# A change to a kernel

A Trainium2 kernel in raw Bass. Each change is traced through the code before it is run; then its result is given, and at the end why.

## The inputs

From the reference program:

~~~python
D_MODEL = 1024
BATCH = 1
SEQ = 512
DEPTH = 2
GRID_W = 64
CTX_LEN = 256
EPS = 1e-6
ROPE_THETA = 10000.0
Q_BLOCK = 128
A_HEADS = 8
A_NOPE = 64
A_ROPE = 32
A_V = 64
A_QK = A_NOPE + A_ROPE
KV_LORA = 256
Q_LORA = 768
A_WIDTH = A_HEADS * A_V
B_HEADS = 4
B_DK = 64
B_DV = 128
B_KW = B_HEADS * B_DK
B_WIDTH = B_HEADS * B_DV
GATE_RANK = 16
GATE_TAU = 16.0
CHUNK = 64
C_HEADS = 16
C_HD = 64
C_WIDTH = C_HEADS * C_HD
WIN_ROWS = 8
WIN_COLS = 16
EVEN_SPLITS = (Q_LORA, KV_LORA, A_ROPE, A_WIDTH, B_KW, B_KW, B_WIDTH, 2 * GATE_RANK, B_WIDTH)
EVEN_IN = sum(EVEN_SPLITS)
ODD_IN = 4 * C_WIDTH
N_EVEN = (DEPTH + 1) // 2
N_ODD = DEPTH // 2
HEAD_DIM = 64
N_HEADS_MOBA = 8
N_HEADS_DIL = 8
N_HEADS_EVEN = N_HEADS_MOBA + N_HEADS_DIL
EVEN_WIDTH = N_HEADS_EVEN * HEAD_DIM
MOBA_BLOCK = 256
MOBA_TOPK = 3
MOBA_Q_CHUNK = 32
DIL_PAIRS = ((128, 1), (512, 4), (2048, 16))
N_HEADS_DIFF = 8
DIFF_HEAD_DIM = 64
DIFF_WIDTH = N_HEADS_DIFF * 2 * DIFF_HEAD_DIM
DIFF_Q_BLOCK = 128
def setup_inputs(seed=0):
    out = dict(first_inputs(seed))
    for name, value in second_inputs(seed + 1).items():
        if name != "x":
            out[name + "_2"] = value
    return out
def setup_inputs(seed=0):
    import zlib
    import numpy as np
    out = dict(_drawn_inputs(seed))
    spreads = {}
    factors = {'norm_g': 2.777,
     'ev_q_norm': 8.0,
     'ev_w_uq': 3.455,
     'ev_kv_norm': 8.0,
     'ev_q_gain': 8.0,
     'ev_k_gain': 8.0,
     'ev_gate_b': 6.049,
     'ev_gla_norm': 5.365,
     'od_q_gain': 8.0,
     'od_k_gain': 8.0,
     'od_rpb': 8.0,
     'even_norm_2': 7.739,
     'odd_lambda_q1_2': 7.984,
     'odd_lambda_k1_2': 5.828,
     'odd_lambda_k2_2': 5.196,
     'odd_subln_2': 3.956,
     'ffn_conv_b_2': 8.0,
     'ffn_norm_2': 3.674}
    for name, (base, spread) in spreads.items():
        noise = np.random.default_rng([zlib.crc32(name.encode()), seed]).standard_normal(out[name].shape)
        drawn = base * np.exp(spread * noise) if base else spread * noise
        out[name] = jnp.asarray(drawn.astype(out[name].dtype))
    for name, factor in factors.items():
        out[name] = (out[name] * factor).astype(out[name].dtype)
    return out
~~~

## The kernel

This version passes the check below. Parts that the changes do not touch are left out, as marked.

~~~python
import math
from contextlib import ExitStack
import numpy as np
import concourse.bass as bass
from concourse import mybir
F32 = mybir.dt.float32
F32R = mybir.dt.float32r
ACT = mybir.ActivationFunctionType
ALU = mybir.AluOpType
AX = mybir.AxisListType
D, L, C = 1024, 512, 256
N = L + C
# ... lines 13 to 15 left out
FC = D_FF // 128
# ... lines 17 to 20 left out
GLR, GK, GQ, GV, QLAT, KVLAT, ZA, ZB, ROW = 0, 1, 3, 5, 9, 15, 17, 21, 25
EV_CHUNKS = 25
# ... lines 23 to 27 left out
FIRST_TILE = {}
# ... lines 29 to 35 left out
ADA_TILE = [TILES, TILES + 4, 0, 4]
# ... lines 37 to 52 left out
def program(nc, tokens, cond, weights, vec, con, gate_w, rpb, late, lam_in, out):
    ctx = ExitStack()
    with ctx:
# ... lines 56 to 62 left out
        SB = sbuf("SB", 53184 - 2 * KC * N - SLOTS * TILE)
        PS = ctx.enter_context(nc.psum_tensor("PS", [128, 8, 512], F32))
        sems = {}
        def sem(name):
            if name not in sems:
                sems[name] = ctx.enter_context(nc.semaphore(name))
            return sems[name]
# ... lines 70 to 73 left out
        def chunked(t, at, chunks, width, parts=128):
            return t[0:parts, at:at + chunks * width].rearrange("p (c n) -> p c n", c=chunks)
        def view(at, chunks, width, parts=128):
            return chunked(SB, at, chunks, width, parts)
        def hview(at, chunks, width, parts=128):
# ... lines 79 to 85 left out
        MOD = SB[:, area(96):top[0]].rearrange("p (c s) -> p c s", s=2)
# ... lines 87 to 93 left out
        BIG = (top[0] + 7) // 8 * 8
# ... lines 95 to 101 left out
        IDENT = con_("ident", 128)
# ... lines 103 to 129 left out
        PROJ = view(BIG, EV_CHUNKS + 1, N)
        TMP = BIG + (EV_CHUNKS + 1) * N
# ... lines 132 to 134 left out
        GLOG = [hview(1536 * z, 6, 256) for z in range(2)]
# ... lines 136 to 139 left out
        KTS = [view(TMP + 4608, 2, N), hview(1536, 2, N)]
# ... lines 141 to 143 left out
        def tiles(name, n, body):
# ... lines 145 to 149 left out
            def turn(eng):
                def one(i):
                    for j in range(SLOTS):
                        body(i + (head + j) // 8, (head + j) % 8, i + (g0 + head) // SLOTS, j)
                if full >= 2:
                    with eng.Fori(0, full) as i:
                        one(i)
                elif full == 1:
                    one(0)
                for t in range(head + SLOTS * full, n):
                    body(t // 8, t % 8, (g0 + t) // SLOTS, (g0 + t) % SLOTS)
# ... lines 161 to 178 left out
        def after(name):
            i = NAMES.index(name) + 1
            return evacuated(NAMES[i]) if i < len(NAMES) else tuple(ev_now)
        def wait_projected(eng, name):
            a, d = after(name)
            if a:
                eng.wait_ge(sem("evac_act"), a)
            eng.wait_ge(sem("evac_dve"), d)
# ... lines 187 to 195 left out
        def project_pe(pe, name, n, src, k, ntok, m=128, ready=None):
            a0, d0, split = ev_base[name]
            if a0:
                pe.wait_ge(sem("evac_act"), a0)
            if d0:
                pe.wait_ge(sem("evac_dve"), d0)
            banks = 8 if ntok == L else 4
            def body(q, s, rnd, slot):
                pe.wait_ge(sem(f"w_ready{slot}"), (rnd + 1) * 16)
                if not (isinstance(q, int) and 8 * q + s < banks):
                    if split == "both":
                        cnt = q * 4 + ((s // 2 - 3) if banks == 8 else ((s - 4) // 2 + 1))
                        pe.wait_ge(sem("evac_dve" if s % 2 else "evac_act"), cnt + (d0 if s % 2 else a0))
                    else:
                        pe.wait_ge(sem("evac_dve"), q * 8 + (s + 1 - banks + d0))
                for c in range(k):
                    if ready and isinstance(q, int) and 8 * q + s == 0:
                        pe.wait_ge(sem(ready[0]), ready[1] + c + 1)
                    for b, lo, hi in halves(ntok):
                        bank = s if banks == 8 else 2 * (s % 4) + b
# ... lines 216 to 219 left out
        class Modulation:
            def __init__(self, k, bank, turned_bank, row):
                self.k, self.bank, self.turned_bank, self.row = k, bank, turned_bank, row
                self.t0 = ADA_TILE[k] if k < 4 else FIRST_TILE["ada1"] + 4 * (k - 4) if k < 10 else FIRST_TILE["ada2"] + 4 * (k - 10)
                self.chunk = 4 * ADA[k]
            def pe(self, pe):
                for j in range(4):
                    t = self.t0 + j
                    if self.k < 2:
                        w = RAW[:, 4 * self.k + j, :]
                        pe.wait_ge(sem(f"raw_in{4 * self.k + j}"), 16)
                    else:
                        w = W[:, t % SLOTS, :]
                        pe.wait_ge(sem(f"w_ready{t % SLOTS}"), (t // SLOTS + 1) * 16)
                    for c in (2 * j, 2 * j + 1):
                        at = 32 * (c % 4)
                        last = pe.matmul(PS[at:at + 32, self.bank, :], COND[:, 32 * c:32 * c + 32],
                                         w[:, (c % 2) * 512:(c % 2) * 512 + 512], start=(c < 4), stop=(c >= 4))
                    last.then_inc(sem("raw_used" if self.k < 2 else "tile_used"), 1)
            def copied(self, act):
                if self.k < 2:
                    act.wait_ge(sem("raw_used"), 4 * self.k + 4)
                else:
                    act.wait_ge(sem("tile_used"), self.t0 + 4)
                act.activation(self.row, PS[:, self.bank, :], ACT.Copy).then_inc(sem("ada_copied"), 1)
            def turned(self, pe):
                pe.wait_ge(sem("ada_copied"), self.k + 1)
                if self.k == 3 or 5 <= self.k < 11:
                    pe.wait_ge(sem("mod_added"), self.k)
                for b in range(4):
                    last = pe.matmul(PS[:, self.turned_bank, 2 * b:2 * b + 2], self.row[:, b * 128:b * 128 + 128],
                                     SB[:, vec_at + VEC["sel"]:vec_at + VEC["sel"] + 2], start=True, stop=True)
                last.then_inc(sem("ada_turned"), 1)
            def added(self, v):
                v.wait_ge(sem("ada_turned"), self.k + 1)
                at = vec_at + VEC["ada_b"] + self.chunk
                v.tensor_tensor(MOD[:, self.chunk:self.chunk + 4, :], PS[:, self.turned_bank, 0:8].rearrange("p (c s) -> p c s", s=2),
                                SB[:, at:at + 4].unsqueeze(2).broadcast_to([128, 4, 2]), ALU.add).then_inc(sem("mod_added"), 1)
# ... lines 258 to 277 left out
        def late_hi_one(act, name, c):
            act.wait_ge(sem("evac_dve"), evacuated(LATE_NORMS[name][1])[1] + c + 1)
# ... lines 280 to 283 left out
        def late_squares_act(act, name):
            k = 8 * list(LATE_NORMS).index(name)
            for c in range(KC):
                act.wait_ge(sem("evac_dve"), evacuated(LATE_NORMS[name][1])[1] + c + 1)
# ... lines 288 to 290 left out
        def late_sum_dve(v, name):
            k = 8 * list(LATE_NORMS).index(name)
            c0 = norm(LATE_NORMS[name][0], 0)[1]
            for c in range(1, KC):
# ... lines 295 to 297 left out
                v.tensor_tensor(XSUM, XSQ[0] if c == 1 else XSUM, XSQ[c % 2], ALU.add).then_inc(sem("sq_taken"), 2 if c == 1 else 1)
        def late_sum_pe(pe, name):
            pe.wait_ge(sem("sq_taken"), 8 * list(LATE_NORMS).index(name) + 8)
            pe.wait_ge(sem("evac_dve"), after(LATE_NORMS[name][1])[1])
# ... lines 302 to 309 left out
        def final_squares_act(act):
            c0 = norm("n_fin", 8)[1]
            for c in range(KC):
                act.wait_ge(sem("evac_dve"), evacuated("down1")[1] + c + 1)
# ... lines 314 to 316 left out
        def final_sum_dve(v, c):
# ... lines 318 to 320 left out
            v.tensor_tensor(XSUM, XSQ[0] if c == 1 else XSUM, XSQ[c % 2], ALU.add).then_inc(sem("sq_taken"), 2 if c == 1 else 1)
        def final_sum_pe(pe):
            pe.wait_ge(sem("evac_dve"), evacuated("down1")[1] + 1)
# ... lines 324 to 329 left out
        def residual_split_dve(v, name, add):
            h0 = split_at[name][0]
            for c in range(KC + 1):
                if c < KC:
                    add(c)
                if c >= 1:
                    v.wait_ge(sem("h_hi"), h0 + c)
                    v.scalar_tensor_tensor(H_LO[:, c - 1, :], X[:, c - 1, 0:L], gain_late(name, c - 1), H_HI[:, c - 1, :].bitcast(F32),
                                           ALU.mult, ALU.subtract).then_inc(sem("h_lo"), 1)
# ... lines 339 to 388 left out
        half_at = {"ev_in": 0, "ev_out": EV_CHUNKS, "od_q": EV_CHUNKS + 8,
                   "od_out": (EV_CHUNKS + 38, EV_CHUNKS + 40), "e2_out": (EV_CHUNKS + 46, EV_CHUNKS + 48),
                   "df_out": (EV_CHUNKS + 54, EV_CHUNKS + 56)}
# ... lines 392 to 399 left out
        def first_pe(pe, t, h):
            pe.wait_ge(sem("half_lo"), 2 * t + h + 1)
            for c in range(4 * h, 4 * h + 4):
                if t == 0:
                    pe.wait_ge(sem("h_lo"), c + 1)
                hi, lo = (W_FIRST[:, t, k, c * 128:c * 128 + 128] for k in range(2))
                for b, at, end in halves(N):
                    dst = PS[:, 2 * t + b, 0:end - at]
                    pe.matmul(dst, hi, HN_HI[:, c, at:end], start=(c == 0), stop=False)
# ... lines 409 to 415 stand in the diff
                if early and 8 * q + s < 3:
                    return
                act.wait_ge(sem(f"w_ready{slot}"), (rnd + 1) * 16)
                for h in range(2):
                    if isinstance(q, int) and w0 + 8 * q + s == 0:
                        pass
                    elif h == 0:
                        act.wait_ge(sem("half_used"), q * 8 + (w0 + s))
                    else:
                        act.wait_ge(sem("tile_used"), q * 8 + (g0 + s))
                    act.activation(W_HALF[:, h, 0, :], W[:, slot, h * 512:h * 512 + 512], ACT.Copy)\
                       .then_inc(sem("half_hi"), 1)
                if early and 8 * q + s == 3:
                    take(0, 0)
# ... lines 430 to 436 stand in the diff
                for h in range(2):
                    if name == "ev_in" and isinstance(q, int) and 8 * q + s < 3:
                        first_lo(g, 8 * q + s, h)
                        continue
                    g.wait_ge(sem("half_hi"), q * 16 + (2 * (w0 + s) + h + 1))
# ... lines 442 to 448 stand in the diff
                pe.wait_ge(sem("evac_act"), a0)
                pe.wait_ge(sem("evac_dve"), d0)
            banks = 8 if ntok == L else 4
            def body(q, s, rnd, slot):
                if name == "ev_in" and isinstance(q, int) and 8 * q + s < 3:
                    first_pe(pe, 8 * q + s, 1)
                    return
                if not (isinstance(q, int) and 8 * q + s < banks):
                    cnt = q * 4 + ((s // 2 - 3) if banks == 8 else ((s - 4) // 2 + 1))
                    pe.wait_ge(sem("evac_dve" if s % 2 else "evac_act"), cnt + (d0 if s % 2 else a0))
                for h in range(2):
                    pe.wait_ge(sem("half_lo"), q * 16 + (2 * (w0 + s) + h + 1))
                    for c in range(4 * h, 4 * h + 4):
                        if first is not None and isinstance(q, int) and 8 * q + s == 0:
                            pe.wait_ge(sem("h_lo"), first + c + 1)
                        hi, lo = (W_HALF[:, h, k, (c % 4) * 128:(c % 4) * 128 + 128] for k in range(2))
                        for b, at, end in halves(ntok):
                            dst = PS[:, s if banks == 8 else 2 * (s % 4) + b, 0:end - at]
                            pe.matmul(dst, hi, HN_HI[:, c, at:end], start=(c == 0), stop=False)
# ... lines 468 to 473 stand in the diff
            pe.wait_ge(sem("w_low"), low0 + 2)
            for k in range(KC + 1):
                for t in range(2):
# ... lines 477 to 479 left out
                    if c == 0:
                        pe.wait_ge(sem("evac_dve"), banks_free + t + 1)
# ... lines 482 to 489 left out
        def project_split_pe(pe, name):
# ... lines 491 to 493 left out
            pe.wait_ge(sem("evac_act"), a0)
            def body(q, s, rnd, slot):
                t = 8 * q + s if isinstance(q, int) else None
# ... lines 497 to 503 left out
                pe.wait_ge(sem("evac_dve"), q * 8 + (s - 7 + d0))
# ... lines 505 to 513 left out
        def result(s, ntok, m=128):
# ... lines 515 to 517 left out
        def evac_act(act, name, n, dst, ntok, m=128):
            g0 = FIRST_TILE[name]
            def body(q, s, rnd, slot):
                if s % 2 == 0:
                    act.wait_ge(sem("tile_used"), q * 8 + (g0 + s + 1))
                    act.activation(dst[:, q * 8 + s, 0:ntok], result(s, ntok, m), ACT.Copy)\
                       .then_inc(sem("evac_act"), 1)
            tiles(name, n, body)(act)
        def evac_dve(v, name, n, dst, ntok, m=128):
            g0 = FIRST_TILE[name]
            def body(q, s, rnd, slot):
                if s % 2:
# ... lines 530 to 533 left out
                    v.tensor_copy(dst[:, q * 8 + s, 0:ntok], result(s, ntok, m)).then_inc(sem("evac_dve"), 1)
            tiles(name, n, body)(v)
        def residual_one(v, name, ntok, gate):
            g0 = FIRST_TILE[name]
            def add(t):
# ... lines 539 to 546 left out
                last.then_inc(sem("evac_dve"), 1)
# ... lines 548 to 562 left out
        def norm_act(act, name, src, sq, chunks, ntok, width, eps, rs, ready):
# ... lines 564 to 566 left out
            for c in range(chunks):
                if not callable(ready):
                    act.wait_ge(sem("evac_dve"), evacuated(ready)[1] + c + 1)
                act.activation(sq[:, c, 0:ntok], src[:, c, 0:ntok], ACT.Square).then_inc(sem("squared"), 1)
            act.wait_ge(sem("summed"), i + 1)
            act.activation(rs, result(0, ntok), ACT.Ln, bias=EPSV[:, eps:eps + 1], scale=1.0 / width).then_inc(sem("rs_log"), 1)
            act.wait_ge(sem("rs_log"), i + 1)
            act.activation(rs, rs, ACT.Exp, scale=-0.5).then_inc(sem("rs_ready"), 1)
        def norm_some_pe(pe, name, sq, some, chunks, ntok, at=0):
# ... lines 576 to 598 left out
        class Projected:
# ... lines 600 to 616 left out
            def pe(self, pe, att):
                pe.wait_ge(sem("evac_act"), after(self.prev)[0])
                first_two_pe(pe, self.name, self.d0 - 8)
                for t in range(2, 24):
# ... lines 621 to 635 left out
                    if t < 16:
                        if t < 6:
                            pe.wait_ge(sem("evac_dve"), self.d0 - 7 + t)
                        else:
                            pe.wait_ge(sem("qk_raw"), self.raw0 + t - 5)
                        for c in range(KC):
                            whi, wlo = hi[:, c * 128:c * 128 + 128], lo[:, c * 128:c * 128 + 128]
                            dst = PS[:, t % 6, :]
# ... lines 644 to 647 left out
                    else:
                        half, pair = (t - 16) // 4, (t - 16) % 4
                        for c in range(2):
                            for tb in range(4):
# ... lines 652 to 658 left out
                                dst = PS[:, self.value_bank(half, tb), :]
                                hhi, hlo = (x[:, 2 * pair + c, tb * 128:tb * 128 + 128] for x in (H_HI, H_LO))
                                first, end = pair == 0 and c == 0, pair == 3 and c == 1
# ... lines 662 to 675 left out
            def act(self, act, output, att):
                for t in range(0 if self.early else 4, 26):
# ... lines 678 to 708 left out
                    if k in (19, 23):
                        half = (k - 16) // 4
# ... lines 711 to 715 left out
                        for tb in range(4):
                            if tb < 3:
                                act.wait_ge(sem("v_ready"), 6 * self.k + 3 * half + tb + 1)
# ... lines 719 to 727 left out
            def turned(self, v, r):
# ... lines 729 to 732 left out
                v.tensor_tensor(self.T1[:, r % 2, :], x, self.CS, ALU.mult).then_inc(sem("qk_cos"), 1)
                v.wait_ge(sem("qk_turned"), self.turn0 + r + 1)
                v.tensor_tensor(self.T2[:, r % 2, :], PS[:, 6 + r % 2, :], self.SN, ALU.mult).then_inc(sem("qk_sin"), 1)
# ... lines 736 to 835 left out
        class Latent:
# ... lines 837 to 857 left out
            def bank(self, u):
# ... lines 859 to 1111 left out
        class Window:
# ... lines 1113 to 1147 left out
                    eng.wait_ge(sem("evac_dve"), self.d0 + u // 2 + 1)
                else:
                    eng.wait_ge(sem("evac_act"), self.a0 + u // 2 + 1)
            def value_out(self, eng, k):
                if k % 2:
                    eng.wait_ge(sem("evac_dve"), self.vd0 + k // 2 + 1)
                else:
                    eng.wait_ge(sem("evac_act"), self.va0 + k // 2 + 1)
# ... lines 1156 to 1190 left out
            def out_pe(self, pe):
                for t in range(8):
                    if t >= 4:
                        pe.wait_ge(sem("evac_dve"), self.d_ev + t - 3)
                    for h in range(2):
                        pe.wait_ge(sem("half_lo"), 2 * (self.gate0 + t) + h + 1)
                        for c in range(4 * h, 4 * h + 4):
# ... lines 1198 to 1200 left out
                            for b, at, end in halves(N):
                                dst = PS[:, 2 * (t % 4) + b, 0:end - at]
# ... lines 1203 to 1207 left out
                pe.wait_ge(sem("evac_dve"), self.d_ev + 6)
# ... lines 1209 to 1215 left out
                pe.wait_ge(sem("evac_dve"), self.d_ev + 7)
# ... lines 1217 to 1231 left out
            def unit_pe(self, pe, u):
# ... lines 1233 to 1235 left out
                    pe.wait_ge(sem("evac_dve"), self.d_ev + 8)
# ... lines 1237 to 1240 left out
                for h in range(2):
                    pe.wait_ge(sem("half_lo"), 2 * (self.w0 + u) - 4 + h + 1)
                    for c in range(4 * h, 4 * h + 4):
                        hi, lo = (W_HALF[:, h, k, (c % 4) * 128:(c % 4) * 128 + 128] for k in range(2))
                        for b, at, end in halves(self.tokens(u)):
                            dst = PS[:, self.banks(u)[b], 0:end - at]
# ... lines 1247 to 1260 left out
            def values_pe(self, pe):
                for i in range(8):
                    for h in range(2):
                        pe.wait_ge(sem("half_lo"), 2 * (self.w0 + 24 + i) - 4 + h + 1)
                        c = 2 * (i % 4) + h
                        for b in range(6):
                            bank = (6 * (i // 4) + b) % 8
# ... lines 1268 to 1303 left out
                act.wait_ge(sem("evac_dve"), self.d_ev + c + 1)
# ... lines 1305 to 1333 left out
            def square(self, act, n):
                x, ntok, _, _, _ = self.head(n)
# ... lines 1336 to 1339 left out
            def factor(self, act, n):
                _, ntok, _, eps, scale = self.head(n)
# ... lines 1342 to 1348 left out
            def take(self, act, u):
                self.done(act, u)
                act.activation(self.out(u), self.ps(u), ACT.Copy).then_inc(sem("evac_act"), 1)
            def take_value(self, eng, copy, k):
                half, b = divmod(k, 6)
# ... lines 1354 to 1377 left out
                            self.take_value(act, lambda o, i: act.activation(o, i, ACT.Copy), k).then_inc(sem("evac_act"), 1)
                for k in range(6, 12, 2):
                    self.take_value(act, lambda o, i: act.activation(o, i, ACT.Copy), k).then_inc(sem("evac_act"), 1)
            def out_dve(self, v):
                self.split_lo(v, 7)
                add = residual_one(v, "ev_out", N, lambda t, b: MOD[:, 16 + t, b:b + 1])
# ... lines 1384 to 1389 left out
                        v.wait_ge(sem("evac_dve"), self.d_ev + t + 1)
# ... lines 1391 to 1420 left out
            def dve(self, v):
                for u in range(25):
                    if u % 2 and u < 24:
                        self.done(v, u)
                        v.tensor_copy(self.out(u), self.ps(u)).then_inc(sem("evac_dve"), 1)
                    if 4 <= u < 20:
                        x, ntok, gain, _, _ = self.head(u - 4)
# ... lines 1428 to 1430 left out
                    self.take_value(v, lambda o, i: v.tensor_copy(o, i), k).then_inc(sem("evac_dve"), 1)
# ... lines 1432 to 1448 left out
                eng.wait_ge(sem("evac_act"), a)
                eng.wait_ge(sem("evac_dve"), d)
                eng.wait_ge(sem("ho_normed"), 16)
        class Pairs:
# ... lines 1453 to 1492 left out
            def bank(self, s, a):
# ... lines 1494 to 1712 left out
        class Differences(Pairs):
# ... lines 1714 to 1798 left out
            def blend(self, v, s):
# ... lines 1800 to 1803 left out
                v.scalar_tensor_tensor(r, self.small(16, s, 0), NLAM, self.small(32, s, 1), ALU.mult, ALU.mult).then_inc(sem("df_ratio"), 1)
                v.wait_ge(sem("df_ratio"), s + 1)
                v.scalar_tensor_tensor(self.p(s, 0), self.p(s, 1), r, self.p(s, 0), ALU.mult, ALU.add).then_inc(sem("df_blended"), 1)
            def dve(self, v):
                for s in range(self.S + self.lag + 4):
                    if s < self.S:
                        self.masked(v, s)
                    if 0 <= s - 1 < self.S:
                        self.blend(v, s - 1)
                        if s - 1 in self.final:
# ... lines 1814 to 1817 left out
                            v.scalar_tensor_tensor(ATS[:, 48 + 4 * (u % 2):52 + 4 * (u % 2)], ATS[:, at:at + 4], 128 * DIFF_EPS,
                                                   ATS[:, at:at + 4], ALU.mult, ALU.mult).then_inc(sem("df_levelled"), 1)
                    if s - self.lag - 3 in self.final:
                        u = self.final.index(s - self.lag - 3)
                        v.wait_ge(sem("df_rs"), u + 1)
                        v.scalar_tensor_tensor(self.dest(self.units[u][0]), PS[:, 6 + u % 2, :], vec_("subln"), self.RT,
                                               ALU.mult, ALU.mult).then_inc(sem("at_out"), 1)
# ... lines 1825 to 1887 left out
        RS = SB[:, BIG + 11264:BIG + 11264 + N]
        def gain_mod(layer):
            return lambda c, b: MG[:, 8 * layer + c, b:b + 1]
        def gain_vec(name, off=0):
# ... lines 1892 to 1898 stand in the diff
        GLA_FIRST = [all(c[2] != b for c in GLA_ORDER[:m]) for m, (_, _, b) in enumerate(GLA_ORDER)]
        DECAYS = [STAT[:, 32:56], STAT[:, 0:24]]
        GWB = SB[0:33, TMP:TMP + 512]
        KD_RAW = OT[:, :, 0:384]
        block = ctx.enter_context(nc.Block())
        @block.sync
        def _(sp):
# ... lines 1906 to 1915 left out
            for s in range(SLOTS):
                sp.wait_ge(sem("tile_used"), s + 1)
                sp.dma_start(W[:, s, :], weights[SLOTS + s]).then_inc(sem(f"w_ready{s}"), 16)
                if s == 1:
                    sp.dma_start(SB[:, con_at:con_at + NCON], con).then_inc(sem("con_in"), 16)
                    sp.dma_start(GWB, gate_w).then_inc(sem("con_in"), 16)
# ... lines 1922 to 1964 left out
        def _(g):
# ... lines 1966 to 1974 left out
            split_halves_pool(g, "ev_in", EV_CHUNKS)
            g.wait_ge(sem("con_in"), 32)
# ... lines 1977 to 1984 left out
        def _(pe):
# ... lines 1986 to 1997 left out
            first_pe(pe, 0, 0)
            START_MOD[2].turned(pe)
            START_MOD[3].pe(pe)
# ... lines 2001 to 2013 stand in the diff
                if u >= 2:
                    pe.wait_ge(sem("gla_turned"), u - 1)
# ... lines 2016 to 2052 stand in the diff
                pe.wait_ge(sem("states"), 2 * m + 1)
                if m >= 1:
                    pe.wait_ge(sem("gla_out"), m)
                for p in range(2):
# ... lines 2057 to 2060 left out
                    for k in range(2):
                        half = k if z == 0 else 1 - k
                        for r in range(2):
                            at = p * 128 + half * 64
                            last = pe.matmul(PS[:, 2 + r, at:at + 64],
                                             ST[64 * r:64 * r + 64, 3 * z + (2 * n + k) % 3, p * 128:p * 128 + 128],
                                             QTS[z][64 * r:64 * r + 64, p, b * 128 + half * 64:b * 128 + half * 64 + 64],
                                             start=False, stop=(k == 1))
                last.then_inc(sem("gla_o"), 1)
            for m, (z, n, b) in enumerate(GLA_ORDER):
                pe.wait_ge(sem("gla_qk"), 1 if z == 0 else 2 if n < 3 else 3)
                if m >= 1:
# ... lines 2073 to 2079 stand in the diff
                if m == 0:
                    pe.wait_ge(sem("exp_b"), 2)
                    pe.wait_ge(sem("st_zero"), 1)
                else:
                    pe.wait_ge(sem("states"), 2 * m)
# ... lines 2085 to 2091 stand in the diff
                if m >= 1:
                    outputs(m - 1)
                if m - 1 in MOD_STEPS:
                    GLA_MOD[MOD_STEPS.index(m - 1)].turned(pe)
                if m in MOD_STEPS:
                    GLA_MOD[MOD_STEPS.index(m)].pe(pe)
# ... lines 2098 to 2108 left out
            def ffn_pe(l):
                project_split_pe(pe, f"up{l}")
                d0 = ev_base[f"up{l}"][1]
                def body(q, s, rnd, slot):
                    t = 8 * q + s
                    first, end = t == 0, t == FC - 1
# ... lines 2115 to 2119 left out
                    for n in [4, 5, 6, 7, 0, 1, 2, 3] if first else range(8):
                        if first:
                            pe.wait_ge(sem("evac_dve"), d0 + 36 + (n + 4) % 8 + 1)
                        for u in together:
                            hi, lo = (down_w(l, u)[:, k, n * 128:n * 128 + 128] for k in range(2))
                            ghi, glo = down_g(l, u)
                            pe.matmul(PS[:, n, :], hi, ghi, start=first, stop=False)
# ... lines 2127 to 2142 left out
        def _(act):
# ... lines 2144 to 2178 left out
            def take_ev(q, s):
                if s % 2 == 0:
                    if isinstance(q, int) and 8 * q + s < 3:
                        act.wait_ge(sem("ev_early"), s + 1)
# ... lines 2183 to 2197 stand in the diff
                qt, kt = (t[z].rearrange("p c n -> p (c n)") for t in (QTS, KTS))
                act.wait_ge(sem("gate_b"), z + 1)
                if z == 0:
                    act.activation(qt, SB_, ACT.Exp)
                    act.activation(kt, SB_, ACT.Exp, scale=-1.0)
                    act.activation(DECAYS[z], SB_[:, at:1536:64], ACT.Exp).then_inc(sem("exp_b"), 1)
                    act.wait_ge(sem("gate_d"), z + 1)
                    act.activation(KDECS[z].rearrange("p b n -> p (b n)"), SD, ACT.Exp).then_inc(sem("exp_d"), 1)
                else:
                    act.activation(qt, SB_, ACT.Exp)
                    act.activation(DECAYS[z], SB_[:, at:1536:64], ACT.Exp)
                    act.wait_ge(sem("gate_d"), z + 1)
                    act.activation(kt, SB_, ACT.Exp, scale=-1.0).then_inc(sem("exp_b"), 1)
                    act.activation(KD_RAW, SD.rearrange("p (c n) -> p c n", c=4), ACT.Exp).then_inc(sem("exp_d"), 1)
            for m, (z, n, b) in enumerate(GLA_ORDER):
                if m == 0:
                    GLA_MOD[0].copied(act)
# ... lines 2215 to 2217 left out
                        act.wait_ge(sem("gla_kd"), 3)
# ... lines 2219 to 2224 left out
                if m == 0:
                    GLA_MOD[1].copied(act)
                if m < 8:
                    last = act.activation(PROJ[:, ZA + m, :], PROJ[:, ZA + m, :], ACT.Silu)
# ... lines 2229 to 2246 left out
            def ffn_act(l):
                def body(q, s):
                    act.wait_ge(sem("evac_dve"), q * 8 + (ev_base[f"up{l}"][1] + s + 1))
# ... lines 2250 to 2289 left out
        def _(v):
            chain = Chain(v, "dve_chain")
            v.wait_ge(sem("vec_in"), 16)
            def gain_of(l, lo, n):
                at = vec_at + VEC["norm_g"] + 8 * l + lo
                return v.scalar_tensor_tensor(MG[:, 8 * l + lo:8 * l + lo + n, :], MOD[:, 24 * l + 8 + lo:24 * l + 8 + lo + n, :], 1.0,
                                              SB[:, at:at + n].unsqueeze(2).broadcast_to([128, n, 2]), ALU.add, ALU.mult)
            for n, (a, b) in enumerate([(0, 1), (2, 3), (0, 2), (4, 5), (0, 4), (6, 7), (0, 6)]):
# ... lines 2298 to 2300 left out
                v.tensor_tensor(H[:, a, :], H[:, a, :], H[:, b, :], ALU.add).then_inc(sem("sq_added"), 1)
            v.wait_ge(sem("rs_ready"), 1)
            for part in range(2):
                for c in range(4 * part, 4 * part + 4):
                    v.tensor_tensor(H[:, c, :], X[:, c, :], RS0, ALU.mult).then_inc(sem("normed"), 1)
# ... lines 2306 to 2310 left out
                for c in range(4 * part, 4 * part + 5):
                    if c < 4 * part + 4:
                        v.wait_ge(sem("normed"), c + 1)
                        v.tensor_scalar(H[:, c, L:N], H[:, c, L:N], MG[:, c, 1:2], MOD[:, c, 1:2], ALU.mult, ALU.add)\
                         .then_inc(sem("ctx_shifted"), 1)
                    if c > 4 * part:
                        v.wait_ge(sem("h_hi"), c)
                        v.tensor_tensor(HN_LO[:, c - 1, :], H[:, c - 1, :], HN_HI[:, c - 1, :].bitcast(F32), ALU.subtract)\
                         .then_inc(sem("h_lo"), 1)
# ... lines 2320 to 2342 stand in the diff
                v.scalar_tensor_tensor(q, q, 0.125, PROJ[:, GQ:GQ + 2, lo:hi], ALU.mult, ALU.mult)
                v.tensor_tensor(k, k, PROJ[:, GK:GK + 2, lo:hi], ALU.mult).then_inc(sem("gla_qk"), 1)
                v.wait_ge(sem("exp_d"), z + 1)
                kd, kt = (t.rearrange("p b n -> p (b n)")[:, 2 * lo:2 * hi] for t in (KDECS[z], KTM))
                if z == 0:
                    v.tensor_tensor(kd, kd, kt, ALU.mult).then_inc(sem("gla_kd"), 1)
                else:
                    kd, kt = (t.rearrange("p (c n) -> p c n", c=2) for t in (kd, kt))
                    v.tensor_tensor(kd, KD_RAW[:, lo // 192:hi // 192, :], kt, ALU.mult).then_inc(sem("gla_kd"), 1)
            def add_out(m):
# ... lines 2353 to 2355 left out
                for r in range(2):
                    o = OT[:, r:4:2, b * 128:b * 128 + 128]
                    last = v.tensor_tensor(o, o, PS[:, 2 + r, 0:256].rearrange("p (h n) -> p h n", h=2), ALU.add)
                last.then_inc(sem("gla_out"), 1)
            for m, (z, n, b) in enumerate(GLA_ORDER):
                if m == 0:
                    scaled_qk(0, 0, N)
                if m == 1:
                    scaled_qk(1, N // 2, N)
                v.wait_ge(sem("att_raw"), m + 1)
                if m >= 2:
# ... lines 2367 to 2373 stand in the diff
                v.wait_ge(sem("updates"), m + 1)
                for k in range(2):
                    s = 2 * n + k
                    half = k if z == 0 else 1 - k
                    if m == 0 and k == 0:
                        v.wait_ge(sem("st_zero"), 1)
                    else:
                        v.wait_ge(sem("states"), 2 * m + k)
                    for p in range(2):
# ... lines 2383 to 2389 stand in the diff
                if m >= 1 and not GLA_FIRST[m - 1]:
                    add_out(m - 1)
                if m - 1 in MOD_STEPS:
                    GLA_MOD[MOD_STEPS.index(m - 1)].added(v)
# ... lines 2394 to 2408 left out
            def ffn_dve(l):
                name = f"up{l}"
                g0, d0, w0 = FIRST_TILE[name], ev_base[name][1], split_at[name][1]
                def conv(q, s):
                    if isinstance(q, int):
# ... lines 2414 to 2418 left out
                    v.scalar_tensor_tensor(a[:, 1:L], u[:, 0:L - 1], w1, a[:, 1:L], ALU.mult, ALU.add)\
                     .then_inc(sem("conv_mid"), 1)
                    v.wait_ge(sem("conv_mid"), q * 8 + (44 * l + s + 1))
                    v.scalar_tensor_tensor(a[:, 2:L], u[:, 0:L - 2], w0, a[:, 2:L], ALU.mult, ALU.add)\
                     .then_inc(sem("conved"), 1)
                    if s % 2:
                        v.wait_ge(sem("conved"), q * 8 + (44 * l + s + 1))
                        v.wait_ge(sem("gate_silu"), q * 4 + (FC * l + s // 2 + 1))
                        v.tensor_tensor(G[:, q * 4 + s // 2, :], a, SG[:, (s // 2) % 2, :], ALU.mult).then_inc(sem("acted"), 1)
# ... lines 2428 to 2432 left out
                def scaled(q, s):
# ... lines 2434 to 2436 left out
                    v.tensor_tensor(pieces(UT[:, s % 2, :]), pieces(PS[:, s, :]), XRS, ALU.mult).then_inc(sem("evac_dve"), 1)
# ... lines 2438 to 2465 left out
            def down_one(l):
                def add(n):
# ... lines 2468 to 2471 left out
                    v.tensor_tensor(X[:, n, 0:L], PS[:, n, :], X[:, n, 0:L], ALU.add).then_inc(sem("evac_dve"), 1)
# ... lines 2473 to 2477 left out
            v.tensor_reduce(STAT[:, 26:28], P2[:, 0:2, :], AX.X, ALU.add).then_inc(sem("lam_dots"), 1)
# ... lines 2479 to 2509 left out
    for z, (inc, strict) in enumerate([(m <= l, m > l), (m >= l, m < l)]):
# ... lines 2511 to 2518 left out
        for half in range(2):
# ... lines 2520 to 2536 left out
    at = 0
# ... lines 2538 to 2548 left out
def kernel(**inputs):
# ... lines 2550 to 2560 left out
    at = np.cumsum([0, 768, 256, 32, 512, 256, 256, 512, 32, 512])
# ... lines 2562 to 2567 left out
    for k, part_at in enumerate(ADA):
        first = ADA_TILE[k] if k < 4 else FIRST_TILE["ada1"] + 4 * (k - 4) if k < 10 else FIRST_TILE["ada2"] + 4 * (k - 10)
# ... lines 2570 to 2576 left out
    dst = weights[FIRST_TILE["ukv"]:FIRST_TILE["ukv"] + 3].reshape(3, 128, 2, 512)
# ... lines 2578 to 2628 left out
    for at, qs, ks in [(0, (0, 7), (0, 1, 6, 7)), (512, (1, 2), (0, 1, 2, 3))]:
# ... lines 2630 to 2651 left out
~~~

## The check

Each version is built for the chip and then run in the instruction-level simulator with its race detector on. The run must end, and the outputs must be finite and agree with the reference within bounds. A version can fail by a data race, a semaphore race, a deadlock, NaN or inf, wrong values, a read of memory that it has not written, or a refusal by the build. The simulator fills memory that was never written with NaN and refuses most reads of bytes that still belong to an earlier tile.

## Change 1, to the kernel above

~~~diff
--- before.py
+++ after.py
@@ -409,7 +409,7 @@
                     pe.matmul(dst, hi, HN_LO[:, c, at:end], start=False, stop=False)
                     last = pe.matmul(dst, lo, HN_HI[:, c, at:end], start=False, stop=(c == KC - 1))
             last.then_inc(sem("ev_early" if h else "half_used"), 1)
-        def split_halves_act(act, name, n, take):
+        def split_halves_act(act, name, n, take, last=True):
             g0, w0 = FIRST_TILE[name], half_at[name]
             def body(q, s, rnd, slot):
                 early = name == "ev_in" and isinstance(q, int)
@@ -430,7 +430,8 @@
                 if not (isinstance(q, int) and 8 * q + s == 0):
                     take(q if s else q - 1, (s - 1) % 8)
             tiles(name, n, body)(act)
-            take((n - 1) // 8, (n - 1) % 8)
+            if last:
+                take((n - 1) // 8, (n - 1) % 8)
         def split_halves_pool(g, name, n):
             w0 = half_at[name]
             def body(q, s, rnd, slot):
@@ -442,7 +443,7 @@
                     g.tensor_tensor(W_HALF[:, h, 1, :], W[:, slot, h * 512:h * 512 + 512],
                                     W_HALF[:, h, 0, :].bitcast(F32), ALU.subtract).then_inc(sem("half_lo"), 1)
             tiles(name, n, body)(g)
-        def project_halves_pe(pe, name, n, ntok, first=None):
+        def project_halves_pe(pe, name, n, ntok, first=None, midway=None):
             a0, d0, split = ev_base[name]
             w0 = half_at[name]
             if a0:
@@ -468,6 +469,8 @@
                             pe.matmul(dst, hi, HN_LO[:, c, at:end], start=False, stop=False)
                             last = pe.matmul(dst, lo, HN_HI[:, c, at:end], start=False, stop=(c == KC - 1))
                     last.then_inc(sem("tile_used" if h else "half_used"), 1)
+                    if midway and h == 0 and isinstance(q, int) and 8 * q + s == n - 1:
+                        midway()
             tiles(name, n, body)(pe)
         def first_two_pe(pe, name, banks_free):
             h0, low0 = split_at[name][0], low_at[name]
@@ -1892,7 +1895,7 @@
             aps = [vec_(name, off + c) for c in range(8 if name not in ("q_norm", "kv_norm") else (6 if name == "q_norm" else 2))]
             return lambda c, b: aps[c]
         START_MOD = [Modulation(k, (6, 7, 6, 6)[k], (0, 1, 7, 7)[k], SB[:, BIG + 512 * (k % 2):BIG + 512 * (k % 2) + 512]) for k in range(4)]
-        GLA_MOD = [Modulation(4 + k, 6, 1, PROJ[:, ROW, 0:512]) for k in range(6)]
+        GLA_MOD = [Modulation(4 + k, 7, 1, PROJ[:, ROW, 0:512]) for k in range(6)]
         MOD_STEPS = (0, 1, 2, 4, 6, 8)
         LATE_MOD = [Modulation(10 + k, 2, 3 + 2 * k, SB[:, BIG:BIG + 512]) for k in range(2)]
         GLA_ORDER = [(z, n, [[4, 5, 0, 1, 2, 3], [5, 4, 3, 2, 1, 0]][z][n]) for n in range(6) for z in range(2)]
@@ -2001,13 +2004,10 @@
             START_MOD[3].turned(pe)
             first_pe(pe, 1, 0)
             first_pe(pe, 2, 0)
-            project_halves_pe(pe, "ev_in", EV_CHUNKS, N)
-            pe.wait_ge(sem("con_in"), 32)
-            pe.wait_ge(sem("gate_one"), 1)
             GR = PROJ[:, GLR, :]
             def logits(z):
                 for b in range(6):
-                    last = pe.matmul(PS[:, (4, 1)[z] + b // 2, (b % 2) * 256:(b % 2) * 256 + 256], GR[0:33, b * 128:b * 128 + 128],
+                    last = pe.matmul(PS[:, (5, 1)[z] + b // 2, (b % 2) * 256:(b % 2) * 256 + 256], GR[0:33, b * 128:b * 128 + 128],
                                      GWB[:, 256 * z:256 * z + 256], start=True, stop=True)
                 last.then_inc(sem("logits"), 1)
             def turn(u):
@@ -2016,37 +2016,43 @@
                 for k in range(4):
                     blk = PROJ[:, GV + k, u * 128:u * 128 + 128] if u < 6 else \
                         PROJ[:, GK + k % 2, (2 * (u - 6) + k // 2) * 128:(2 * (u - 6) + k // 2) * 128 + 128]
-                    last = pe.transpose(PS[:, (7, 0)[u % 2], k * 128:k * 128 + 128], blk, IDENT)
+                    last = pe.transpose(PS[:, (4, 0)[u % 2], k * 128:k * 128 + 128], blk, IDENT)
                 last.then_inc(sem("gla_turn"), 1)
-            pe.wait_ge(sem("evac_act"), after("ev_in")[0] - 1)
-            pe.wait_ge(sem("evac_dve"), after("ev_in")[1])
-            logits(0)
-            turn(0)
-            wait_projected(pe, "ev_in")
-            for u in range(1, 4):
-                turn(u)
-            logits(1)
-            for u in range(4, 9):
-                turn(u)
-            pe.wait_ge(sem("gla_turned"), 9)
-            for z in range(2):
-                pe.wait_ge(sem("gates"), z + 1)
-                if z:
-                    pe.wait_ge(sem("exp_b"), 1)
+            def first_logits():
+                pe.wait_ge(sem("con_in"), 32)
+                pe.wait_ge(sem("gate_one"), 1)
+                pe.wait_ge(sem("evac_act"), after("ev_in")[0] - 1)
+                pe.wait_ge(sem("evac_dve"), after("ev_in")[1])
+                logits(0)
+            def inclusive(z):
                 for b in range(6):
                     for c in range(2):
                         at = 768 * c + 128 * b
-                        last = pe.matmul(PS[:, 4 + at // 512, at % 512:at % 512 + 128], GLOG[z][:, b, 128 * c:128 * c + 128],
+                        last = pe.matmul(PS[:, 5 + at // 512, at % 512:at % 512 + 128], GLOG[z][:, b, 128 * c:128 * c + 128],
                                          con_("tri", 128, 128 * z), start=True, stop=True)
                 last.then_inc(sem("gate_b"), 1)
-                if z:
-                    pe.wait_ge(sem("exp_d"), 1)
-                else:
-                    pe.wait_ge(sem("gates"), 2)
+            def strict(z):
                 for b in range(6):
                     last = pe.matmul(PS[:, 1 + b // 2, (b % 2) * 256:(b % 2) * 256 + 256], con_("strict", 128, 128 * z),
                                      GLOG[z][:, b, :], start=True, stop=True)
                 last.then_inc(sem("gate_d"), 1)
+            project_halves_pe(pe, "ev_in", EV_CHUNKS, N, midway=first_logits)
+            turn(0)
+            wait_projected(pe, "ev_in")
+            logits(1)
+            pe.wait_ge(sem("gates"), 1)
+            inclusive(0)
+            for u in range(1, 5):
+                turn(u)
+            pe.wait_ge(sem("gates"), 2)
+            strict(0)
+            for u in range(5, 9):
+                turn(u)
+            pe.wait_ge(sem("exp_b"), 1)
+            inclusive(1)
+            pe.wait_ge(sem("exp_d"), 1)
+            strict(1)
+            pe.wait_ge(sem("gla_turned"), 9)
             def outputs(m):
                 z, n, b = GLA_ORDER[m]
                 pe.wait_ge(sem("att_kept"), m + 1)
@@ -2073,7 +2079,7 @@
                     pe.wait_ge(sem("att_kept"), m)
                 for h in range(4):
                     p, r = divmod(h, 2)
-                    last = pe.matmul(PS[:, (0, 7)[r], p * 128:p * 128 + 128], KTS[z][64 * r:64 * r + 64, p, b * 128:b * 128 + 128],
+                    last = pe.matmul(PS[:, (0, 4)[r], p * 128:p * 128 + 128], KTS[z][64 * r:64 * r + 64, p, b * 128:b * 128 + 128],
                                      QTS[z][64 * r:64 * r + 64, p, b * 128:b * 128 + 128], start=True, stop=True)
                 last.then_inc(sem("att_raw"), 1)
                 pe.wait_ge(sem("gla_kd"), 1 if z == 0 else 2 if n < 3 else 3)
@@ -2085,7 +2091,7 @@
                 for k in range(2):
                     for h in range(4):
                         p, r = divmod(h, 2)
-                        last = pe.matmul(PS[64 * r:64 * r + 64, 4 + k, p * 128:p * 128 + 128],
+                        last = pe.matmul(PS[64 * r:64 * r + 64, 5 + k, p * 128:p * 128 + 128],
                                          KDECS[z][64 * k:64 * k + 64, b, h * 64:h * 64 + 64],
                                          GVT[64 * k:64 * k + 64, b, h * 128:h * 128 + 128], start=True, stop=True)
                 last.then_inc(sem("updates"), 1)
@@ -2183,15 +2189,17 @@
                     else:
                         act.wait_ge(sem("tile_used"), q * 8 + (FIRST_TILE["ev_in"] + s + 1))
                     act.activation(PROJ[:, q * 8 + s, :], result(s, N), ACT.Copy).then_inc(sem("evac_act"), 1)
-            split_halves_act(act, "ev_in", EV_CHUNKS, take_ev)
+            split_halves_act(act, "ev_in", EV_CHUNKS, take_ev, last=False)
             for z in range(2):
                 act.wait_ge(sem("logits"), z + 1)
                 G6 = GLOG[z].rearrange("p b n -> p (b n)")
-                bank = (4, 1)[z]
+                bank = (5, 1)[z]
                 chain.link(act.activation(G6, PS[:, bank:bank + 3, :].rearrange("p b n -> p (b n)"), ACT.Abs))
                 chain.link(act.activation(G6, G6, ACT.Exp, scale=-1.0))
                 act.activation(G6, G6, ACT.Ln, bias=1.0).then_inc(sem("softplus"), 1)
-            SB_ = PS[:, 4:7, :].rearrange("p b n -> p (b n)")
+                if z == 0:
+                    take_ev((EV_CHUNKS - 1) // 8, (EV_CHUNKS - 1) % 8)
+            SB_ = PS[:, 5:8, :].rearrange("p b n -> p (b n)")
             SD = PS[:, 1:4, :].rearrange("p b n -> p (b n)")
             for z in range(2):
                 at = 63 if z == 0 else 0
@@ -2320,23 +2328,23 @@
             v.wait_ge(sem("evac_act"), 1)
             v.memset(PROJ[32:33, GLR, :], 1.0).then_inc(sem("gate_one"), 1)
             evac_dve(v, "ev_in", EV_CHUNKS, PROJ, N)
-            wait_projected(v, "ev_in")
             v.wait_ge(sem("con_in"), 32)
             def gates(z):
-                bank = (4, 1)[z]
+                bank = (5, 1)[z]
                 v.wait_ge(sem("softplus"), z + 1)
                 G6 = GLOG[z].rearrange("p b n -> p (b n)")
                 v.scalar_tensor_tensor(G6, PS[:, bank:bank + 3, :].rearrange("p b n -> p (b n)"), 0.0, G6, ALU.min, ALU.subtract)\
                  .then_inc(sem("gates"), 1)
+            gates(0)
             for u in range(9):
                 v.wait_ge(sem("gla_turn"), u + 1)
                 dst = GVT[:, u, :] if u < 6 else KTM[:, 2 * (u - 6):2 * (u - 6) + 2, :].rearrange("p b n -> p (b n)")
-                v.tensor_copy(dst, PS[:, (7, 0)[u % 2], :]).then_inc(sem("gla_turned"), 1)
-                if u == 3:
-                    gates(0)
+                v.tensor_copy(dst, PS[:, (4, 0)[u % 2], :]).then_inc(sem("gla_turned"), 1)
+                if u == 2:
+                    gates(1)
+            wait_projected(v, "ev_in")
             v.memset(ST[:, 0, :], 0.0)
             v.memset(ST[:, 3, :], 0.0).then_inc(sem("st_zero"), 1)
-            gates(1)
             def scaled_qk(z, lo, hi):
                 v.wait_ge(sem("exp_b"), z + 1)
                 q, k = (t[z][:, :, lo:hi] for t in (QTS, KTS))
@@ -2367,7 +2375,7 @@
                     v.wait_ge(sem("gla_o"), m - 1)
                 for r in range(2):
                     last = v.scalar_tensor_tensor(ATT[:, m % 2, 256 * r:256 * r + 256].rearrange("p (h n) -> p h n", h=2),
-                                                  PS[:, (0, 7)[r], 0:256].rearrange("p (h n) -> p h n", h=2), 3e38,
+                                                  PS[:, (0, 4)[r], 0:256].rearrange("p (h n) -> p h n", h=2), 3e38,
                                                   con_("keep", 128, 128 * z).unsqueeze(1).broadcast_to([128, 2, 128]),
                                                   ALU.min, ALU.mult)
                 last.then_inc(sem("att_kept"), 1)
@@ -2383,7 +2391,7 @@
                         at = 12 * p + 2 * b + half
                         last = v.scalar_tensor_tensor(ST[:, 3 * z + (s + 1) % 3, p * 128:p * 128 + 128],
                                                       ST[:, 3 * z + s % 3, p * 128:p * 128 + 128], DECAYS[z][:, at:at + 1],
-                                                      PS[:, 4 + half, p * 128:p * 128 + 128], ALU.mult, ALU.add)
+                                                      PS[:, 5 + half, p * 128:p * 128 + 128], ALU.mult, ALU.add)
                     last.then_inc(sem("states"), 1)
                 if m == 1:
                     scaled_qk(1, 0, N // 2)
~~~

### Trace

1. Hunks in order.
- `split_halves_act` gains `last=True`, which guards the closing `take`.
- `project_halves_pe` gains `midway`, called after the h=0 half of tile n-1.
- `GLA_MOD` bank goes 6 to 7.
- PE: logits(0) moves to banks 5-7 and is issued midway. Turns use banks 4/0. `inclusive` uses banks 5-7, `strict` uses 1-3, and the order is interleaved. Attention goes to banks 0/4 and updates to banks 5/6.
- ACT: `take_ev` of chunk 24 moves after softplus z=0. The logits bank and `SB_` become 5:8.
- DVE: gates(0) comes before the turns, gates(1) after u==2, and `wait_projected` and the ST memsets after the loop. The bank numbers follow.

2. Is `midway` ever called? It needs an int q with 8*q+s == 24. `tiles` uses `body(i + (head + j) // 8, (head + j) % 8, ...)` over SLOTS steps, so q advances 8 tiles per trip only with SLOTS = 8. START_MOD[2] and [3] use tiles 0-7, and t=24, the last of the 25 tiles, likely falls to the tail `for t in range(head + SLOTS * full, n)` with Python ints. The computation of head is left out. With t=24 in the tail, the call happens once.

3. Do the waits inside `first_logits` close a cycle? PE has issued tile 23 and half 0 of tile 24.
- `evac_act >= after[0]-1` is 12 evens, through chunk 22. ACT takes chunk 22 after splitting tile 23, before splitting tile 24, and that take needs only tile 22's `tile_used`.
- `evac_dve` needs chunk 23, whose `tile_used` PE has already issued.
- `gate_one` comes from DVE before `evac_dve`. `con_in` is loaded at s==1 of the sync queue.
- Tile 24's ACT halves need tile 23's `tile_used` at most.
There is no cycle.

4. Does logits(0) hit a live bank? With 4 pairs, chunk 24 accumulates in banks 0,1, chunk 23 used 6,7, chunk 22 used 4,5 and chunk 21 used 2,3. Logits b=0..5 go to 5+b//2 = 5,6,7. Chunks 22 and 23 are evacuated by the waits. The open group in banks 0,1 keeps its written-bits, since the Trainium skill's PSUM page says a first matmul clears only its own bank. The second half then adds correctly.

5. Can ACT's write of `GLOG[0]` overtake PE reads of the projection input? This is the sharp place: logits(0) is signalled before tile 24's half 1 has run. `GLOG = hview(1536 * z, 6, 256)`, with the body of `hview` left out. If it lies over the H storage of eight 768-wide chunks, z=0 covers words 0-1535, chunks 0 and 1, and z=1 covers chunks 2 and 3. Half 0 reads c=0..3 and half 1 reads c=4..7. Tile 24 is the last tile, so chunks 0-3 have had their last read before the logits matmuls. The tensor-engine page says matmuls start and complete in program order, so `logits` implies those reads are done. The split point matches the layout exactly.

6. May DVE now write GVT too early, since `wait_projected` was moved? The first copy waits `gla_turn >= 1`. `turn(0)` is queued after both halves of tile 24, so every chunk of the input has been read. Turn 0 reads PROJ chunks 5-8, evacuated under the waits of step 3. Its bank 4 held chunk 22, also covered.

7. Chunk 24's evacuation: ACT runs Abs, Exp, Ln for z=0, then `take_ev(3, 0)`, with `tile_used` satisfied by half 1. This is the 13th even, so `evac_act` reaches its full value. PE's `wait_projected` passes, then logits(1) writes banks 1,2,3. Bank 1 is free by that evacuation, and 2,3 by chunk 21's. ACT's z=1 wait needs logits 2, with nothing held behind it. The producer of each is reachable.

8. Order of the middle section, by hand.
- PE `gates >= 1`: DVE gates(0) needs softplus 1, and ACT's read of 5-7 precedes it. `inclusive(0)`: at runs to 768+640=1408, bank 5+2=7, in range.
- Turns 1..4: turn 1 uses bank 0, after chunk 24 has left. Turn 2 waits gla_turned 1, turn 3 waits 2, turn 4 waits 3.
- DVE copies u=0,1,2, then gates(1), which needs softplus 2. PE's turn 4 needs only gla_turned 3, already given. Then `gates >= 2` is met. `strict(0)` writes banks 1-3, whose logits both readers have finished.
- Turns 5..8 need gla_turned 4..7; DVE continues from u=3. Turn 8 uses bank 4.
- `exp_b >= 1` frees 5-7 for `inclusive(1)`, and `exp_d >= 1` frees 1-3 for `strict(1)`. GLOG[1] is ready by gates 2.

9. ACT exps now begin before the turns end; does an output overlay something still read? KDECS[0] is later combined with KTM, and QTS[0], KTS[0] and KDECS[0] are used beside GVT, so they are live together with the turn outputs. KTS[0] is at TMP+4608. GWB at TMP..TMP+512 is last read by logits(1), queued before `gate_b` 1. For z=1, `KTS[1]` is hview(1536), over GLOG[1]: ACT waits `gate_d` 2, set after strict(1). A z=1 query tile over GLOG[0] would be written after gate_b 2, and strict(0) is ahead of it in PE order. KD_RAW in OT follows gate_d 2, behind turn 8. The bases of QTS, OT and KTM are left out, so this rests on those lifetimes.

10. Steady GLA loop banks: attention 0/4, mod turned 1, outputs 2/3, updates 5/6, modulation row 7. All are disjoint. At m=0 attention enters bank 4 after `gla_turned >= 9`. Updates enter 5,6 after `exp_b >= 2`. Modulation enters bank 7 later in the same trip, behind that wait too. Outputs(0) and turned bank 1 come in trip 1, after `gla_kd >= 2`, which needs exp_d 2. DVE reads `(0, 4)[r]` and `5 + half`, matching the writers, and ACT's `copied` uses `self.bank`.

11. DVE: `st_zero` is raised before the m=0 use by PE and DVE. `wait_projected` still precedes `scaled_qk`, the first DVE read of the even PROJ chunks. The ST memsets come after all turn copies and need nothing from PE beyond the `gla_turn` waits of those copies. The stages after GLA, with new last readers on banks 4, 6 and 7, are in left-out lines. On DVE the update reads precede the final `add_out`, so a wait on the last output would cover them, and modulation finishes by trip 9.

12. Weighing: no fault appears in the printed lines. The riskiest access is ACT's write of `GLOG[0]` while tile 24's second half still streams. It is closed by `for c in range(4 * h, 4 * h + 4)` with `h == 0` before `midway()`. The residual risk lies in hidden overlays and in the stage after GLA. The forecast is that it will pass.

Verdict before the run: it passes the check (chance of passing: 82 in 100).

### Result

The version failed with a data race.

~~~text
RaceCondition: Single-core race (core 0)
READ(SB) without proper synchronization with prior op WRITE(SB) which is DVE instruction #60, but this READ is only synchronized with DVE instructions through #59.
Prior Instruction I-15905 : DVE TensorCopy wait:S[gla_turn]>=8 out=[dt.float32@SB_set+24112:[[32704, 128], [1, 512]]] in=[dt.float32@PS_set:[[4096, 128], [1, 512]]]  update:S[gla_turned]++1
Current Instruction I-15916 : DVE TensorTensor wait:S[exp_d]>=1 out=[dt.float32@SB_set+25136:[[32704, 128], [1, 1536]]] in=[dt.float32@SB_set+25136:[[32704, 128], [1, 1536]], dt.float32@SB_set+23600:[[32704, 128], [1, 1536]]] op=AluOpType.mult  update:S[gla_kd]++1
~~~

## Trying a fix

The message names the DVE copy behind `gla_turn` 8, that is u = 7, writing 512 columns of `KTM` at 24112. The multiply behind `exp_d` 1 reads `KTM` at 23600 to 25135, the output of copies 6 to 8. Turn 8 waits for `gla_turned` 7, and DVE's wait for that turn covers copy 6, instruction #59, but not copies 7 and 8. Before the change PE waited for `gla_turned` 9 ahead of the gate matmuls, so `exp_d` carried all nine copies. Moving that wait behind `strict(1)` broke the path; queue order on DVE does not replace it. DVE needs its own wait for 9 before `scaled_qk`. Placed once after the `ST` memsets, it covers every later `KTM` read and leaves PE's interleaving alone.

~~~diff
--- before.py
+++ after.py
@@ -2346,4 +2346,5 @@
             v.memset(ST[:, 0, :], 0.0)
             v.memset(ST[:, 3, :], 0.0).then_inc(sem("st_zero"), 1)
+            v.wait_ge(sem("gla_turned"), 9)
             def scaled_qk(z, lo, hi):
                 v.wait_ge(sem("exp_b"), z + 1)
~~~

All nine copies are issued before the new wait, each raises `gla_turned` by one, and none depends on a later DVE instruction, so the wait ends and orders copies 7 and 8 before the multiply. No count changes. `st_zero` already guards the memsets at m = 0. What remains is a second fault hidden behind the first: overlays or bank waits in left-out lines, chiefly after the GLA loop. That risk is moderate. Chance of passing: 85 in 100.

The patched version passed the check.

The pass confirms that the missing wait was the only fault this check finds; the patched version was not run on a chip. The patch cures the fault, since the wait counts completed copies. It orders a little more than the fault needs: DVE now waits before the two `QTS` and `KTS` multiplies, which read no `KTM`. Beside `v.wait_ge(sem("exp_d"), z + 1)` the same wait would stand behind those two multiplies and still ahead of the `KTM` multiply; that place was not run.

## Why change 1 failed

The rule, in the message and in the Trainium skill's Vector page, is that queue order on DVE does not order a read after a write; a completion wait does. Before change 1, that wait reached DVE by way of PE and ACT.

On a chip, two memsets and two multiplies stand between the last copy and the read. That page measured the stale read gone after one intervening DVE op, so harm is unlikely. Not run.

The trace in hindsight. Step 11 stopped short. Its words "The ST memsets come after all turn copies" are true, but the step checked where the memsets stand and whether `wait_projected` covers PROJ, and did not ask what completes the KTM copies before DVE reads them. Step 8 counted the waits of turns 5 to 8 (`gla_turned` 4 to 7) and stopped there; step 9 treated KTM as merely live and did not ask when it was ready. Step 12's "no fault appears in the printed lines" is therefore false: the copies, the multiply and the waits between them are all printed.

Assumed without checking: that copies earlier on DVE's own queue had landed. The diff shows `pe.wait_ge(sem("gla_turned"), 9)` removed and put back later, and the printed `v.wait_ge(sem("exp_d"), z + 1)`, followed by the multiply with `kt` from `KTM`, names the reader. Following `exp_d` 1 back through `gate_d` 1 to `strict(0)` ends at `gla_turned` 3 by way of PE. Nine are needed.

To carry over. When a change moves a wait on one engine later, follow every semaphore raised between its old place and its new one to its waiters, and recount what each still proves, including an engine's reads of data that it wrote itself.
